# Residual stage after the mixing and MLP branches: gain multiply of the last output tile, and its ordering with the squares and PSUM reads

A Trainium2 kernel in raw Bass, reviewed for correctness before it was run.

## The reference

~~~python
import jax, jax.numpy as jnp
from jax import lax
import numpy as np
D_MODEL = 2048
BATCH = 1
SEQ = 256
DEPTH = 1
GRID_W = 64
MIX_WIDTH = D_MODEL
CONV_WIDTH = MIX_WIDTH // 2
NA_HEADS = 16
NA_HEAD_DIM = (MIX_WIDTH - CONV_WIDTH) // NA_HEADS
NA_WIDTH = NA_HEADS * NA_HEAD_DIM
CONV_KERNEL = 31
WIN_ROWS_MAX = 8
WIN_COLS = 16
D_FF = 4 * D_MODEL
IN_COLS = 2 * CONV_WIDTH + 3 * NA_WIDTH
RMS_EPS = 1e-6
LN_EPS = 1e-5
NEG_INF = -1e30
def rms_norm(x, g):
    xf = x.astype(jnp.float32)
    y = xf * lax.rsqrt(jnp.mean(xf * xf, axis=-1, keepdims=True) + RMS_EPS)
    return (y * g.astype(jnp.float32)).astype(x.dtype)
def layer_norm(x, g, b):
    xf = x.astype(jnp.float32)
    mu = jnp.mean(xf, axis=-1, keepdims=True)
    xc = xf - mu
    var = jnp.mean(xc * xc, axis=-1, keepdims=True)
    y = xc * lax.rsqrt(var + LN_EPS) * g.astype(jnp.float32) + b.astype(jnp.float32)
    return y.astype(x.dtype)
def conformer_conv_group(a, gate, w_dw, b_dw, ln_g, ln_b):
    u = a * jax.nn.sigmoid(gate)
    u = lax.conv_general_dilated(
        u, w_dw[:, None, :].astype(u.dtype),
        window_strides=(1,),
        padding=[(CONV_KERNEL // 2, CONV_KERNEL // 2)],
        dimension_numbers=("NWC", "WIO", "NWC"),
        feature_group_count=CONV_WIDTH,
    ) + b_dw.astype(u.dtype)
    return jax.nn.silu(layer_norm(u, ln_g, ln_b))
def neighbourhood_attention_group(q, k, v, rpb):
    B, T, _ = q.shape
    rows = T // GRID_W
    kr = min(WIN_ROWS_MAX, rows)
    r = np.arange(rows)
    c = np.arange(GRID_W)
    row_start = np.clip(r - kr // 2, 0, rows - kr)
    row_idx = row_start[:, None] + np.arange(kr)[None, :]
    col_start = np.clip(c - WIN_COLS // 2, 0, GRID_W - WIN_COLS)
    col_mask = (c[None, :] >= col_start[:, None]) & (c[None, :] < col_start[:, None] + WIN_COLS)
    dr = row_idx - r[:, None] + (WIN_ROWS_MAX - 1)
    dc = np.clip(c[None, :] - c[:, None], -(WIN_COLS - 1), WIN_COLS - 1) + (WIN_COLS - 1)
    bias = rpb[:, dr[:, None, :, None], dc[None, :, None, :]].astype(jnp.float32)
    def to_grid(t):
        return t.reshape(B, rows, GRID_W, NA_HEADS, NA_HEAD_DIM)
    qg, kg, vg = to_grid(q), to_grid(k), to_grid(v)
    k_rows = kg[:, row_idx]
    v_rows = vg[:, row_idx]
    s = jnp.einsum("brwhd,brkvhd->bhrwkv", qg, k_rows,
                   preferred_element_type=jnp.float32) * (NA_HEAD_DIM ** -0.5)
    s = jnp.where(col_mask[:, None, :], s + bias, NEG_INF)
    p = jax.nn.softmax(s.reshape(B, NA_HEADS, rows, GRID_W, kr * GRID_W), axis=-1)
    p = p.reshape(s.shape).astype(v.dtype)
    o = jnp.einsum("bhrwkv,brkvhd->brwhd", p, v_rows)
    return o.reshape(B, T, NA_WIDTH)
def first_inputs(seed: int = 0) -> dict:
    key = jax.random.key(seed)
    ks = jax.random.split(key, 16)
    f32 = jnp.float32
    x = jax.random.normal(ks[0], (BATCH, SEQ, D_MODEL), f32)
    w_in = jax.random.normal(ks[1], (DEPTH, D_MODEL, IN_COLS), f32) * D_MODEL ** -0.5
    w_dw = jax.random.normal(ks[2], (DEPTH, CONV_KERNEL, CONV_WIDTH), f32) * CONV_KERNEL ** -0.5
    b_dw = jax.random.normal(ks[3], (DEPTH, CONV_WIDTH), f32) * 0.01
    conv_ln_g = 1.0 + 0.05 * jax.random.normal(ks[4], (DEPTH, CONV_WIDTH), f32)
    conv_ln_b = 0.01 * jax.random.normal(ks[5], (DEPTH, CONV_WIDTH), f32)
    rpb = 0.02 * jax.random.normal(ks[6], (DEPTH, NA_HEADS, 2 * WIN_ROWS_MAX - 1, 2 * WIN_COLS - 1), f32)
    w_out = jax.random.normal(ks[7], (DEPTH, MIX_WIDTH, D_MODEL), f32) * MIX_WIDTH ** -0.5
    w_up = jax.random.normal(ks[8], (DEPTH, D_MODEL, D_FF), f32) * D_MODEL ** -0.5
    w_down = jax.random.normal(ks[9], (DEPTH, D_FF, D_MODEL), f32) * D_FF ** -0.5
    pre_mix_g = 1.0 + 0.05 * jax.random.normal(ks[10], (DEPTH, D_MODEL), f32)
    post_mix_g = 1.0 + 0.05 * jax.random.normal(ks[11], (DEPTH, D_MODEL), f32)
    pre_mlp_g = 1.0 + 0.05 * jax.random.normal(ks[12], (DEPTH, D_MODEL), f32)
    post_mlp_g = 1.0 + 0.05 * jax.random.normal(ks[13], (DEPTH, D_MODEL), f32)
    return {"x": x, "w_in": w_in, "w_dw": w_dw, "b_dw": b_dw, "conv_ln_g": conv_ln_g,
            "conv_ln_b": conv_ln_b, "rpb": rpb, "w_out": w_out, "w_up": w_up, "w_down": w_down,
            "pre_mix_g": pre_mix_g, "post_mix_g": post_mix_g, "pre_mlp_g": pre_mlp_g,
            "post_mlp_g": post_mlp_g}
def first_block(x, w_in, w_dw, b_dw, conv_ln_g, conv_ln_b, rpb, w_out, w_up, w_down,
              pre_mix_g, post_mix_g, pre_mlp_g, post_mlp_g):
    splits = [CONV_WIDTH, 2 * CONV_WIDTH, 2 * CONV_WIDTH + NA_WIDTH, 2 * CONV_WIDTH + 2 * NA_WIDTH]
    for l in range(DEPTH):
        h = rms_norm(x, pre_mix_g[l])
        proj = h @ w_in[l]
        a, gate, q, k, v = jnp.split(proj, splits, axis=-1)
        yc = conformer_conv_group(a, gate, w_dw[l], b_dw[l], conv_ln_g[l], conv_ln_b[l])
        ya = neighbourhood_attention_group(q, k, v, rpb[l])
        mix = jnp.concatenate([yc, ya], axis=-1) @ w_out[l]
        x = x + rms_norm(mix, post_mix_g[l])
        h = rms_norm(x, pre_mlp_g[l])
        f = jnp.square(jax.nn.relu(h @ w_up[l])) @ w_down[l]
        x = x + rms_norm(f, post_mlp_g[l])
    return x
MLA_HEADS = 16
Q_LORA = 512
KV_LORA = 512
QK_NOPE = 128
QK_ROPE = 64
V_HEAD = 128
QK_HEAD = QK_NOPE + QK_ROPE
ROPE_THETA = 10000.0
Q_BLOCK = 128
SGU_WIDTH = D_MODEL
SGU_GROUPS = 8
SGU_GROUP_DIM = SGU_WIDTH // SGU_GROUPS
CHUNK = 128
PEER_HEADS = 8
N_KEYS = 128
N_EXPERTS = N_KEYS * N_KEYS
PEER_TOPK = 16
KEY_DIM = 128
TOKEN_BLOCK = 128
EPS = 1e-6
OFF_CQ = Q_LORA
OFF_CKV = OFF_CQ + KV_LORA
OFF_KPE = OFF_CKV + QK_ROPE
OFF_SGU = OFF_KPE + 2 * SGU_WIDTH
IN_COLS_2 = OFF_SGU + 2 * D_MODEL
def rmsnorm(x, g):
    xf = x.astype(jnp.float32)
    r = lax.rsqrt(jnp.mean(xf * xf, axis=-1, keepdims=True) + EPS)
    return (xf * r).astype(x.dtype) * g
def layernorm(x, g, b):
    xf = x.astype(jnp.float32)
    mu = jnp.mean(xf, axis=-1, keepdims=True)
    var = jnp.mean(jnp.square(xf - mu), axis=-1, keepdims=True)
    return ((xf - mu) * lax.rsqrt(var + EPS)).astype(x.dtype) * g + b
def rope(x, positions):
    d = x.shape[-1]
    freqs = ROPE_THETA ** (-jnp.arange(0, d, 2, dtype=jnp.float32) / d)
    ang = positions.astype(jnp.float32)[..., None] * freqs
    cos = jnp.cos(ang)[:, :, None, :].astype(x.dtype)
    sin = jnp.sin(ang)[:, :, None, :].astype(x.dtype)
    x1, x2 = x[..., : d // 2], x[..., d // 2 :]
    return jnp.concatenate([x1 * cos - x2 * sin, x1 * sin + x2 * cos], axis=-1)
def causal_block_attention(q, k, v):
    B, S, H, Dq = q.shape
    Dv = v.shape[-1]
    nb = S // Q_BLOCK
    qb = q.reshape(B, nb, Q_BLOCK, H, Dq).transpose(1, 0, 2, 3, 4)
    key_pos = jnp.arange(S)
    scale = Dq ** -0.5
    def one_block(args):
        q_blk, blk = args
        s = jnp.einsum("bqhd,bkhd->bhqk", q_blk, k).astype(jnp.float32) * scale
        q_pos = blk * Q_BLOCK + jnp.arange(Q_BLOCK)
        mask = q_pos[:, None] >= key_pos[None, :]
        s = jnp.where(mask[None, None], s, -jnp.inf)
        p = jax.nn.softmax(s, axis=-1).astype(v.dtype)
        return jnp.einsum("bhqk,bkhd->bqhd", p, v)
    o = lax.map(one_block, (qb, jnp.arange(nb)))
    return o.transpose(1, 0, 2, 3, 4).reshape(B, S, H * Dv)
def mla_branch(c_q, c_kv, k_pe, positions, g_q_a, w_uq, g_kv_a, w_ukv):
    B, S, _ = c_q.shape
    q = jnp.einsum("bsr,rhd->bshd", rmsnorm(c_q, g_q_a), w_uq)
    q = jnp.concatenate([q[..., :QK_NOPE], rope(q[..., QK_NOPE:], positions)], axis=-1)
    kv = jnp.einsum("bsr,rhd->bshd", rmsnorm(c_kv, g_kv_a), w_ukv)
    k_nope, v = kv[..., :QK_NOPE], kv[..., QK_NOPE:]
    k_pe = rope(k_pe[:, :, None, :], positions)
    k = jnp.concatenate([k_nope, jnp.broadcast_to(k_pe, (B, S, MLA_HEADS, QK_ROPE))], axis=-1)
    return causal_block_attention(q, k, v)
def sgu_branch(z, ln_g, ln_b, w_spatial, b_spatial):
    z = jax.nn.gelu(z)
    u, v = z[..., :SGU_WIDTH], z[..., SGU_WIDTH:]
    v = layernorm(v, ln_g, ln_b)
    B, S, _ = v.shape
    vg = v.reshape(B, S // CHUNK, CHUNK, SGU_GROUPS, SGU_GROUP_DIM)
    w = w_spatial * jnp.tril(jnp.ones((CHUNK, CHUNK), dtype=w_spatial.dtype))[None]
    mixed = jnp.einsum("gts,bcsgd->bctgd", w, vg) + b_spatial.T[None, None, :, :, None]
    return u * mixed.reshape(B, S, SGU_WIDTH)
def peer_ffn(h, w_pq, peer_keys, peer_u, peer_v):
    B, S, D = h.shape
    q = jnp.einsum("bsd,dhk->bshk", h, w_pq).reshape(B, S, PEER_HEADS, 2, KEY_DIM)
    sub = jnp.einsum("bshpk,hpnk->bshpn", q, peer_keys).astype(jnp.float32)
    s, i = lax.top_k(sub, PEER_TOPK)
    cand = (s[..., 0, :, None] + s[..., 1, None, :]).reshape(B, S, PEER_HEADS, PEER_TOPK * PEER_TOPK)
    cidx = (i[..., 0, :, None] * N_KEYS + i[..., 1, None, :]).reshape(B, S, PEER_HEADS, PEER_TOPK * PEER_TOPK)
    top_s, pos = lax.top_k(cand, PEER_TOPK)
    idx = jnp.take_along_axis(cidx, pos, axis=-1)
    gate = jax.nn.softmax(top_s, axis=-1).astype(h.dtype)
    nt = (B * S) // TOKEN_BLOCK
    hb = h.reshape(nt, TOKEN_BLOCK, D)
    ib = idx.reshape(nt, TOKEN_BLOCK, PEER_HEADS, PEER_TOPK)
    gb = gate.reshape(nt, TOKEN_BLOCK, PEER_HEADS, PEER_TOPK)
    def one_block(args):
        x_blk, i_blk, g_blk = args
        u = jnp.take(peer_u, i_blk, axis=0)
        a = jax.nn.gelu(jnp.einsum("td,thkd->thk", x_blk, u)) * g_blk
        v = jnp.take(peer_v, i_blk, axis=0)
        return jnp.einsum("thk,thkd->td", a, v)
    return lax.map(one_block, (hb, ib, gb)).reshape(B, S, D)
def second_inputs(seed: int = 0) -> dict:
    key = jax.random.key(seed)
    ks = jax.random.split(key, 24)
    f32 = jnp.float32
    nrm = lambda k, shape, scale: jax.random.normal(k, shape, f32) * scale
    gain = lambda k, shape: 1.0 + 0.05 * jax.random.normal(k, shape, f32)
    L = DEPTH
    x = jax.random.normal(ks[0], (BATCH, SEQ, D_MODEL), f32)
    offsets = jax.random.randint(ks[1], (BATCH, 1), 0, 4096, dtype=jnp.int32)
    positions = offsets + jnp.arange(SEQ, dtype=jnp.int32)[None, :]
    return {
        "x": x,
        "positions": positions,
        "g_norm1": gain(ks[2], (L, D_MODEL)),
        "w_in": nrm(ks[3], (L, D_MODEL, IN_COLS_2), D_MODEL ** -0.5),
        "g_q_a": gain(ks[4], (L, Q_LORA)),
        "w_uq": nrm(ks[5], (L, Q_LORA, MLA_HEADS, QK_HEAD), Q_LORA ** -0.5),
        "g_kv_a": gain(ks[6], (L, KV_LORA)),
        "w_ukv": nrm(ks[7], (L, KV_LORA, MLA_HEADS, QK_NOPE + V_HEAD), KV_LORA ** -0.5),
        "sgu_ln_g": gain(ks[8], (L, SGU_WIDTH)),
        "sgu_ln_b": nrm(ks[9], (L, SGU_WIDTH), 0.02),
        "w_spatial": nrm(ks[10], (L, SGU_GROUPS, CHUNK, CHUNK), CHUNK ** -0.5),
        "b_spatial": gain(ks[11], (L, SGU_GROUPS, CHUNK)),
        "b_gate": nrm(ks[12], (L, 2 * D_MODEL), 0.01),
        "w_out": nrm(ks[13], (L, D_MODEL, D_MODEL), D_MODEL ** -0.5),
        "g_norm2": gain(ks[14], (L, D_MODEL)),
        "w_peer_q": nrm(ks[15], (L, D_MODEL, PEER_HEADS, 2 * KEY_DIM), D_MODEL ** -0.5),
        "peer_keys": nrm(ks[16], (L, PEER_HEADS, 2, N_KEYS, KEY_DIM), KEY_DIM ** -0.5),
        "peer_u": nrm(ks[17], (L, N_EXPERTS, D_MODEL), D_MODEL ** -0.5),
        "peer_v": nrm(ks[18], (L, N_EXPERTS, D_MODEL), PEER_HEADS ** -0.5),
        "g_final": gain(ks[19], (D_MODEL,)),
    }
def second_block(x, positions, g_norm1, w_in, g_q_a, w_uq, g_kv_a, w_ukv, sgu_ln_g, sgu_ln_b,
              w_spatial, b_spatial, b_gate, w_out, g_norm2, w_peer_q, peer_keys, peer_u,
              peer_v, g_final):
    for l in range(DEPTH):
        h = rmsnorm(x, g_norm1[l])
        proj = h @ w_in[l]
        c_q = proj[..., :OFF_CQ]
        c_kv = proj[..., OFF_CQ:OFF_CKV]
        k_pe = proj[..., OFF_CKV:OFF_KPE]
        z_sgu = proj[..., OFF_KPE:OFF_SGU]
        gates = jax.nn.sigmoid(proj[..., OFF_SGU:] + b_gate[l])
        o_a = mla_branch(c_q, c_kv, k_pe, positions, g_q_a[l], w_uq[l], g_kv_a[l], w_ukv[l])
        o_b = sgu_branch(z_sgu, sgu_ln_g[l], sgu_ln_b[l], w_spatial[l], b_spatial[l])
        merged = gates[..., :D_MODEL] * o_a + gates[..., D_MODEL:] * o_b
        x = x + merged @ w_out[l]
        h2 = rmsnorm(x, g_norm2[l])
        x = x + peer_ffn(h2, w_peer_q[l], peer_keys[l], peer_u[l], peer_v[l])
    return rmsnorm(x, g_final)
def setup_inputs(seed=0):
    out = dict(first_inputs(seed))
    for name, value in second_inputs(seed + 1).items():
        if name != "x":
            out[name + "_2"] = value
    return out
def reference(
    x, w_in, w_dw, b_dw, conv_ln_g, conv_ln_b, rpb, w_out, w_up, w_down, pre_mix_g, post_mix_g,
    pre_mlp_g, post_mlp_g, positions_2, g_norm1_2, w_in_2, g_q_a_2, w_uq_2, g_kv_a_2, w_ukv_2,
    sgu_ln_g_2, sgu_ln_b_2, w_spatial_2, b_spatial_2, b_gate_2, w_out_2, g_norm2_2, w_peer_q_2,
    peer_keys_2, peer_u_2, peer_v_2, g_final_2,
):
    x = first_block(
        x, w_in, w_dw, b_dw, conv_ln_g, conv_ln_b, rpb, w_out, w_up, w_down, pre_mix_g,
        post_mix_g, pre_mlp_g, post_mlp_g,
    )
    return second_block(
        x, positions_2, g_norm1_2, w_in_2, g_q_a_2, w_uq_2, g_kv_a_2, w_ukv_2, sgu_ln_g_2,
        sgu_ln_b_2, w_spatial_2, b_spatial_2, b_gate_2, w_out_2, g_norm2_2, w_peer_q_2,
        peer_keys_2, peer_u_2, peer_v_2, g_final_2,
    )
_drawn_inputs = setup_inputs
def setup_inputs(seed=0):
    import zlib
    import numpy as np
    out = dict(_drawn_inputs(seed))
    spreads = {}
    factors = {'b_dw': 3.148,
     'conv_ln_b': 4.581,
     'rpb': 6.706,
     'g_norm1_2': 2.685,
     'g_q_a_2': 8.0,
     'g_kv_a_2': 5.564,
     'sgu_ln_g_2': 5.312,
     'sgu_ln_b_2': 26.381,
     'b_spatial_2': 3.853,
     'b_gate_2': 22.818,
     'g_norm2_2': 8.0}
    for name, (base, spread) in spreads.items():
        noise = np.random.default_rng([zlib.crc32(name.encode()), seed]).standard_normal(out[name].shape)
        drawn = base * np.exp(spread * noise) if base else spread * noise
        out[name] = __import__('jax').numpy.asarray(drawn.astype(out[name].dtype))
    for name, factor in factors.items():
        out[name] = (out[name] * factor).astype(out[name].dtype)
    return out
~~~

## The kernel before

This version failed with a data race:

~~~text
PsumBankConflict: PSUM bank conflict (core 0): DVE READ(ps) and the earlier Activation READ(ps) both use PSUM bank 2, partitions 0-31, and nothing orders them: the earlier instruction is Activation instruction #283 and engine DVE is only synchronized with Activation instructions through #281. Two engines may not access one 2048-byte PSUM bank within the same 32-partition quadrant at the same time, reads included and whether or not their bytes overlap (here partitions 0-127 on Activation and 0-127 on DVE): the bank is one single-ported RAM per partition and the hardware does not arbitrate. On trn2 the NEFF runs to completion and NRT reports TRAINIUM_NC_ERROR_TYPE_PSUM_COLLISION (NRT_EXEC_COMPLETED_WITH_ERR, code 1004), a colliding read can return corrupted data and a colliding Activation or DVE write is mostly dropped; measured for every pairing of a PE write, an Activation read or write and a DVE read or write in one block, clean across quadrants and across banks. Order the two with a semaphore wait, or put them on different banks. (neuron-cc's scheduler fences such pairs, in a pass concourse does not run; Tile serializes the accesses to each PSUM bank.)
Prior Instruction I-3885 : ACT Activation wait:S[outs_free]>=30 out=[dt.float32@square_junk_76_set:[[1024, 128], [1, 512]], dt.float32@small_51_set+19:[[64, 128], [1, 1]]] in=[dt.float32@ps_set+1024:[[4096, 128], [1, 512]], 0, 1, 0] func=ActivationFunctionType.Square  update:S[last_tile_squared_7]++1
[cut]
~~~

Parts that the change does not touch are left out, as marked.

~~~python
from contextlib import ExitStack
import concourse.bass as bass
import numpy as np
from concourse import mybir
F32 = mybir.dt.float32
F32R = mybir.dt.float32r
I32 = mybir.dt.int32
U32 = mybir.dt.uint32
U8 = mybir.dt.uint8
ACT = mybir.ActivationFunctionType
ALU = mybir.AluOpType
AX = mybir.AxisListType
P = 128
T = 256
NH = T // P
D = 2048
DC = D // P
CW = D // 2
CC = CW // P
TAPS = 31
PADT = T + TAPS - 1
HEADS, HD = 16, 64
GRID_W, WR, WC = 64, 8, 16
ROWS = T // GRID_W
FF = 4 * D
QUARTERS = FF // D
LORA, NOPE, ROPE, VH = 512, 128, 64, 128
QK = NOPE + ROPE
LC = LORA // P
GROUPS, GD = 8, 256
PH, NKEYS, TOPK = 8, 128, 16
PICKS = PH * TOPK
RING = 4
KPE_W = 256
GR = 8
NEG = -1e30
C_ID, C_NA, C_CAUSAL, C_TRIL, C_FREQ, C_IOTA = 0, 128, 384, 512, 640, 672
C_KEPT = 688
C_ALL = 800
VECS = [("pre_mix_g", DC), ("pre_mlp_g", DC), ("g_norm1_2", DC), ("g_norm2_2", DC), ("conv_ln_g", CC),
        ("conv_ln_b", CC), ("b_dw", CC), ("g_q_a_2", LC), ("g_kv_a_2", LC), ("b_spatial_2", GROUPS)]
VEC_AT = {}
# ... lines 43 to 46 left out
VEC_ROWS = _at
# ... lines 48 to 73 left out
class Core:
    def __init__(self, nc, ctx):
# ... lines 76 to 81 left out
        def sem(name):
            return ctx.enter_context(nc.semaphore(name))
# ... lines 84 to 94 left out
        self.ps = ctx.enter_context(nc.psum_tensor("ps", [P, 8, 512], F32))
# ... lines 96 to 113 left out
    def new(self, *names):
        self.stage += 1
        sems = [self.nc.alloc_semaphore(f"{n}_{self.stage}") for n in names]
        self.past += sems
        return sems
    def clear_semaphores(self):
# ... lines 120 to 128 left out
        for s in self.past:
            self.nc.release_semaphore(s)
# ... lines 131 to 156 left out
    def multiply_slab(self, pe, tile, i, out, th, tl, chunk, start, stop, w=512, low_chunk=None):
# ... lines 158 to 170 left out
        last.then_inc(self.slabs_used, 1)
def multiply_last_slab(core, pe, tile, i, out, th, tl, chunk, first_half_done):
    mm = core.nc.tensor.matmul
    for half in range(NH):
        for k in range(4):
# ... lines 176 to 182 left out
            last = mm(o, lo, wh, start=False, stop=k == 3)
        last.then_inc(core.slabs_used if half else first_half_done, 1)
def tile_view(w, col, width=512):
    rows = w.rearrange("(s c p) n -> s p c n", c=4, p=P)
# ... lines 187 to 326 left out
def residual_tile_stage(core, block, branch, eps, gain_name, junk, nexts=None, evacuate=None, next_w=512):
# ... lines 328 to 333 left out
    def bank(c):
        return core.ps[:, 4 + c % 4, 0:T]
    def gain(c):
        return core.v(gain_name, c)
    def cols(q):
# ... lines 339 to 383 left out
    def _(act):
        def high(q):
            for c in range(4 * q, 4 * q + 4):
                act.wait_ge(x_turned, c + 5)
                nc.scalar.activation(core.th[:, c, :], bank(c), ACT.Copy, scale=gain(c)).then_inc(x_high, 1)
        def high_first(half):
            o = slice(half * P, (half + 1) * P)
            for c in range(4):
                act.wait_ge(x_turned, 4 * half + c + 1)
                nc.scalar.activation(core.th[:, c, o], bank(c)[:, o], ACT.Copy, scale=gain(c)).then_inc(x_high, 1)
        def root(half):
            act.wait_ge(mean_ready, half + 1)
# ... lines 396 to 404 left out
        root(0)
        branch.square(act, 1)
        high_first(0)
        core.split_high_part(act, base, 1, 0)
# ... lines 409 to 426 left out
    def _(dve):
        step = Steps(dve, steps)
        def mean(sums):
            step(nc.vector.tensor_reduce(ms, sums.rearrange("p (h q) -> p h q", h=NH), AX.X, ALU.add))
            nc.vector.tensor_scalar(ms, ms, 1.0 / D, eps, ALU.mult, ALU.add).then_inc(mean_ready, 1)
        def branch_mean(half):
            dve.wait_ge(branch.squared, half + 1)
            mine = ms[:, half:half + 1]
            step(nc.vector.tensor_reduce(mine, parts[:, 4 * half:4 * half + 4], AX.X, ALU.add))
            nc.vector.tensor_scalar(mine, mine, 1.0 / D, eps, ALU.mult, ALU.add).then_inc(mean_ready, 1)
        def branch_factor(half):
            dve.wait_ge(rooted, half + 1)
            newton_root(nc, step, *(z[:, half:half + 1] for z in (ms, rf, tmp)))
        def add(q, halves=range(NH)):
            for half in halves:
                nc.vector.scalar_tensor_tensor(out=x[:, half, cols(q)], in0=branch.gained[:, half, cols(q)],
                                               scalar=rf[:, half:half + 1], in1=x[:, half, cols(q)],
                                               op0=ALU.mult, op1=ALU.add).then_inc(x_ready, 1)
        def low(q):
            for c in range(4 * q, 4 * q + 4):
                dve.wait_ge(x_high, c + 5)
                nc.vector.scalar_tensor_tensor(out=core.tl[:, c, :], in0=bank(c), scalar=gain(c),
                                               in1=core.th[:, c, :].bitcast(F32), op0=ALU.mult,
                                               op1=ALU.subtract).then_inc(x_low, 1)
        def low_first(half):
            o = slice(half * P, (half + 1) * P)
            for c in range(4):
                dve.wait_ge(x_high, 4 * half + c + 1)
                nc.vector.scalar_tensor_tensor(out=core.tl[:, c, o], in0=bank(c)[:, o], scalar=gain(c),
                                               in1=core.th[:, c, o].bitcast(F32), op0=ALU.mult,
                                               op1=ALU.subtract).then_inc(x_low, 1)
        branch.read_first(dve)
        branch_mean(0)
        branch_factor(0)
        dve.wait_ge(*branch.gained_before)
        add(0, (0,))
        branch.read_second(dve)
        if branch.mean_early:
            branch_mean(1)
        low_first(0)
        if not branch.mean_early:
            branch_mean(1)
        branch_factor(1)
        add(0, (1,))
        low_first(1)
        branch.gain_last(dve)
        for q in range(1, 4):
            if q == 3:
                dve.wait_ge(*branch.gained_last)
            add(q)
            core.split_low(dve, base, q)
            low(q)
        core.split_low(dve, base + 1, 0, next_w)
        dve.wait_ge(x_sums, 2 * 4)
        mean(parts_x)
        dve.wait_ge(rooted, 3)
        newton_root(nc, step, ms, core.factor, tmp)
    core.tiles += 1
    core.outs += 1
def mlp_stage(core, block, w_up, w_down, gain_row, gains, total, gained, nexts, scratch, junk):
    nc, base, outs = core.nc, core.tiles - 1, core.outs - 1
    parts = core.small[:, 16:24]
    up_rows = w_up.rearrange("(s c p) n -> s p c n", c=4, p=P)
    down_rows = w_down.rearrange("(s c p) n -> s p c n", c=4, p=P)
    NT = D // 512
    done, core.ahead, LAST = RING + core.ahead, 1, QUARTERS - 1
    def up(q, n):
        return lambda i: up_rows[i, :, :, bass.ds(q * D + n * 512, 512)]
    def down(q, n):
        return lambda i: down_rows[q * 4 + i, :, :, n * 512:(n + 1) * 512]
    with ExitStack() as local:
        core.local = local
        cleared, squared, turned, f_high, f_low, gains_in, added, summed, scaled = core.new(
            "cleared", "squared", "turned", "f_high", "f_low", "gain_rows_in", "quarters_added", "squares_summed",
            "branch_scaled")
        first_half_done, last_read, last_squared = core.new("first_half_done", "last_tile_read", "last_tile_squared")
        fh, fl, relu, square = core.scratch(scratch, ("fh", [P, DC, T], F32R), ("fl", [P, DC, T], F32R),
                                            ("relu", [P, 2, NH, 512]), ("square", [P, 2, NH, 512]))
        @block.sync
        def _(sp):
            sp.dma_start(gains[:], gain_row.partition_broadcast(P)).then_inc(gains_in, 16)
            def quarter(q, last):
                for n in range(1, NT):
# ... lines 510 to 548 left out
        def _(act):
# ... lines 550 to 555 left out
            def high(q, n):
                for half in range(NH):
                    act.wait_ge(turned, q * (2 * NT) + 2 * n + half + 1)
                    nc.scalar.copy(fh[:, 4 * n:4 * n + 4, half * P:(half + 1) * P],
                                   core.ps[:, 4 + half, :].rearrange("p (j t) -> p j t", j=4)).then_inc(f_high, 1)
            def square(n):
                act.wait_ge(core.outs_free, (LAST * (2 * NT) + outs + NT + n) * 2 + 6)
                for half in range(NH):
# ... lines 564 to 585 left out
        def _(pool):
            nc.gpsimd.memset(total[:], 0.0).then_inc(cleared, 1)
            with pool.Fori(0, QUARTERS) as q:
                for n in range(NT):
                    pool.wait_ge(core.outs_free, (q * (2 * NT) + (outs + n)) * 2 + 6)
                    for half in range(NH):
                        r = relu[:, n % 2, half, :]
                        nc.gpsimd.tensor_tensor(square[:, n % 2, half, :], r, r, ALU.mult).then_inc(squared, 1)
        @block.vector
        def _(dve):
            nc.vector.memset(core.small[:, 62:63], 0.0).then_inc(f_low, 2)
            def read_out(q, n):
                tile = q * (2 * NT) + (base + NT + n)
                dve.wait_ge(core.slabs_used, tile * RING + (RING + 2))
                for half in range(NH):
                    o = total[:, half, n * 512:(n + 1) * 512]
                    nc.vector.tensor_tensor(o, core.ps[:, 2 * (n % 2) + half, :], o, ALU.add).then_inc(core.outs_free, 1)
            def low(q, n):
# ... lines 604 to 608 left out
            def scale(n):
                dve.wait_ge(core.outs_free, (LAST * (2 * NT) + outs + NT + n) * 2 + 6)
                for half in range(NH):
                    c = slice(n * 512, (n + 1) * 512)
                    nc.vector.tensor_tensor(gained[:, half, c], total[:, half, c], gains[:, c], ALU.mult).then_inc(scaled, 1)
            def first_tile(q, last_quarter):
                for i in range(RING):
# ... lines 616 to 621 left out
                        if n * RING + i >= done:
                            core.split_low(dve, q * (2 * NT) + (base + n), i)
                        if i == 0 and n > NT:
                            read_out(q, n - 1 - NT)
                        if i == 2 and n <= NT:
                            low(q, n - 1)
                        if last and i == 1 and n > NT:
                            scale(n - 1 - NT)
            dve.wait_ge(cleared, 1)
            others(0, done)
            first_tile(1, 0)
            with dve.Fori(1, LAST) as q:
                others(q)
                first_tile(q + 1, q)
            dve.wait_ge(gains_in, 16)
            others(LAST, last=True)
            core.split_low(dve, base + QUARTERS * 2 * NT, 0)
    last_tile, last_outs = base + QUARTERS * 2 * NT - 1, outs + QUARTERS * 2 * NT - 1
    end = slice((NT - 1) * 512, NT * 512)
    def last_square(act, half):
        act.wait_ge(last_read, half + 1)
        act.wait_ge(summed, 2 * NT - 2)
        nc.scalar.activation(junk[:, half, :], total[:, half, end], ACT.Square,
                             accum_out=parts[:, 4 * half + NT - 1:4 * half + NT]).then_inc(last_squared, 1)
    def read_half(half):
        o = total[:, half, end]
        return nc.vector.tensor_tensor(o, core.ps[:, 2 * ((NT - 1) % 2) + half, :], o, ALU.add)
    def read_first(dve):
        dve.wait_ge(first_half_done, 1)
        read_half(0).then_inc(last_read, 1)
    def read_second(dve):
        dve.wait_ge(core.slabs_used, last_tile * RING + (RING + 2))
        read_half(1).then_inc(last_read, 1)
    def gain_last(dve):
        dve.wait_ge(last_read, 2)
        nc.vector.memset(core.small[:, 62:63], 0.0).then_inc(core.outs_free, 2)
        for half in range(NH):
            nc.vector.tensor_tensor(gained[:, half, end], total[:, half, end], gains[:, end], ALU.mult).then_inc(scaled, 1)
    branch = Branch()
    branch.square, branch.read_first, branch.read_second, branch.gain_last = last_square, read_first, read_second, gain_last
    branch.squared, branch.gained, branch.mean_early = last_squared, gained, False
    branch.gained_before, branch.gained_last = (scaled, 2 * NT - 2), (scaled, 2 * NT)
    core.tiles += QUARTERS * 2 * NT - 1
    core.outs += QUARTERS * 2 * NT - 1
    return branch
def load_biases(sp, rpb, bias, biases_in, n):
    row, k = n // ROWS, n % ROWS
    half, r = row // (P // GRID_W), row % (P // GRID_W)
    src = bass.AP(rpb.tensor, (WR - 1 + k - row) * (2 * WC - 1) + WC - GRID_W,
                  [[1, GRID_W], [(2 * WR - 1) * (2 * WC - 1), HEADS], [1, GRID_W]])
    dst = bias[r * GRID_W:(r + 1) * GRID_W, :, half, k * GRID_W:(k + 1) * GRID_W]
    sp.dma_start(dst, src).then_inc(biases_in[half], 16)
IN_TILES, MIX_TILES, PAIR_TILES = 10, 14, 8
EVEN_BY_ACT = 10
IN_SLABS, MIX_SLABS = IN_TILES * RING, MIX_TILES * RING
TAPS_FROM, TAPS_EACH = 8, 10
def mixing_slab(s):
    if s < IN_SLABS:
        return s // RING, s % RING
    j = s - IN_SLABS
    if j < 8:
        return IN_TILES + j // 2 % 2, 2 * (j // 4) + j % 2
    return IN_TILES + j // RING, j % RING
def last_mixing_slab(t):
    return max(s for s in range(MIX_SLABS) if mixing_slab(s)[0] == t)
def mixing_source(w_in, w_out, s):
    t, r = mixing_slab(s)
    if t < PAIR_TILES:
        at = (0 if t < 4 else 2 * CW) + t % 4 * T
        return tile_view(w_in, at, T)(r), tile_view(w_in, at + CW, T)(r)
    if t < IN_TILES:
        return tile_view(w_in, 4 * CW + (t - 8) * 512)(r)
    return tile_view(w_out, (t - IN_TILES) * 512)(r)
def mixing_stage(core, block, ins, nexts, b):
    nc, base, outs, x = core.nc, core.tiles, core.outs, core.x
    w_in, w_out, rpb, gain_row = (ins[n][0] for n in ("w_in", "w_out", "rpb", "post_mix_g"))
    core.ahead = 1
    const_in, rows_in, taps_in, x_in, rows_turned, rows_copied, taps_turned, taps_copied = core.new(
        "const_in", "rows_in", "taps_in", "x_in", "rows_turned", "rows_copied", "taps_turned", "taps_copied")
    x_turned, x_high, x_low, x_sums, mean_ready, x_rooted, factored = core.new(
        "x_turned", "x_high", "x_low", "x_sums", "mean_ready", "x_rooted", "factor_steps")
    ms, tmp, x_parts = core.small[:, 0:2], core.small[:, 4:6], core.small[:, 24:32]
    scale, side = HD ** -0.5, (TAPS - 1) // 2
    (upper_biases_in, lower_biases_in, windows_made, gates_ready, pads, ones_in, gated_turned, gated_laid, taps) = core.new(
        "upper_biases_in", "lower_biases_in", "windows_made", "gates_ready", "pads", "ones_in", "gated_turned", "gated_laid",
        "taps_done")
    (mean, centred, squared, var, var_in, rooted, normed, sig, affine, silu, c_high, c_low, stat_steps) = core.new(
        "mean", "centred", "squared", "var", "var_in", "rooted", "normed", "sigmoid", "affine", "silu_ready", "conv_high",
        "conv_low", "stat_steps")
    (qk_turned, qk_laid, scored, masked, peaked, exps, inverted, evened, evened_act, probs_turned, probs_laid, mixed, a_high, a_low) = core.new(
        "qk_turned", "qk_laid", "scored", "masked", "peaks_ready", "exps_ready", "inverted", "probs_even", "probs_even_by_act", "probs_turned",
        "probs_laid", "mixed", "attended_high", "attended_low")
    gains_in, summed, scaled = core.new("gain_rows_in", "squares_summed", "branch_scaled")
    first_half_done, last_squared, last_scaled = core.new("first_half_done", "last_tile_squared", "last_tile_scaled")
    biases_in = (upper_biases_in, lower_biases_in)
    parts = core.small[:, 16:24]
    work = [(c, k) for c0 in range(0, CC, 2) for k in range(TAPS) for c in (c0, c0 + 1)]
    taps_slabs = -(-len(work) // TAPS_EACH)
    laid_at = [TAPS_FROM + (2 * TAPS * (p + 1) - 1) // TAPS_EACH for p in range(CC // 2)]
    MEAN, VAR, ROOT = b.stat[:, 0, :], b.stat[:, 1, :], b.stat[:, 2, :]
    MIX_BANKS = (5, 4, 6, 7)
    def evacuated(t):
        return core.outs_free, (t + outs) * 2 + 6
    def used(t):
        return core.slabs_used, base * RING + last_mixing_slab(t) + 3
    def bank(t, half):
        return core.ps[:, 2 * (t % 2) + half, :]
    def chunks(z, g):
        return z[:, 4 * g:4 * g + 4, :]
    def mix_bank(g):
        return core.ps[:, MIX_BANKS[g], :].rearrange("p (c t) -> p c t", c=2)
    def cols(t):
        return slice((t - IN_TILES) * 512, (t - IN_TILES + 1) * 512)
    def x_bank(c):
        return core.ps[:, 4 + c % 4, 0:T]
    def x_gain(c):
        return core.v("pre_mix_g", c)
    def head_biases(h):
        m = b.bias[:, h]
        return bass.AP(m.tensor, m.offset + GRID_W - 1, [list(m.ap[0]), [GRID_W, NH * ROWS], [-1, GRID_W]])
    @block.sync
    def _(sp):
        def some_biases(n0, n):
            for k in range(n0, n0 + n):
                load_biases(sp, rpb, b.bias, biases_in, k)
        sp.dma_start(core.const[:], ins["shape_constants"][:, 0:C_KEPT]).then_inc(const_in, 16)
        sp.dma_start(x[:], ins["x"][0].rearrange("(h p) d -> p h d", p=P)).then_inc(x_in, 16)
        sp.wait_ge(x_in, 16)
        sp.wait_ge(rows_in, 16 * len(VECS))
        for s in range(RING):
            core.load_slab(sp, lambda i: mixing_source(w_in, w_out, s), 0, s, first=True)
        some_biases(0, ROWS)
        for s in range(RING, MIX_SLABS):
            core.load_slab(sp, lambda i: mixing_source(w_in, w_out, s), base + s // RING, s % RING)
            if s < 2 * RING:
                some_biases(ROWS + 2 * (s - RING), 2)
            elif s < 3 * RING:
                some_biases(2 * ROWS + s - RING, 1)
            if s == IN_SLABS + RING:
                sp.wait_ge(silu, 2)
                sp.dma_start(b.gains[:], gain_row.partition_broadcast(P)).then_inc(gains_in, 16)
        for i in range(RING):
            core.load_slab(sp, nexts, base + MIX_TILES, i)
# ... lines 765 to 785 left out
    def _(pe):
# ... lines 787 to 813 left out
        def turn_gated(t):
            pe.wait_ge(*evacuated(t))
            pe.wait_ge(gated_laid, t)
            for c in range(2):
# ... lines 818 to 821 left out
        def turn_heads(u):
            pe.wait_ge(*evacuated(4 + u // 2))
            pe.wait_ge(gated_laid, 4)
            pe.wait_ge(qk_laid, 2 * u)
# ... lines 826 to 847 left out
        def weigh_values(g):
            pe.wait_ge(*evacuated(8 + g // 2))
            pe.wait_ge(probs_laid, 4 * g + 4)
            if g == 0:
# ... lines 852 to 913 left out
    def _(act):
# ... lines 915 to 968 left out
        def exponents(h):
            act.wait_ge(peaked, h + 1)
            for half in range(NH):
                nc.scalar.activation(b.s[:, h % 2, half, :], b.s[:, h % 2, half, :], ACT.Exp,
                                     bias=b.peak[:, h % 2, half:half + 1],
                                     accum_out=b.total[:, h, half:half + 1]).then_inc(exps, 1)
        def even(h):
            act.wait_ge(inverted, h + 1)
# ... lines 977 to 991 left out
        def attended_high(g):
            act.wait_ge(mixed, g + 1)
            nc.scalar.copy(core.th[:, CC + 2 * g:CC + 2 * g + 2, :], mix_bank(g)).then_inc(a_high, 1)
        def square(t, half):
            if t > IN_TILES or half == 0:
                act.wait_ge(summed, t - IN_TILES)
            n = 4 * half + t - IN_TILES
            return nc.scalar.activation(b.junk[:, half, :], bank(t, half), ACT.Square, accum_out=parts[:, n:n + 1])
        def sums(t):
            act.wait_ge(*used(t))
            if t > IN_TILES:
                act.wait_ge(core.outs_free, (t + outs) * 2 + 4)
            square(t, 1).then_inc(summed, 1)
            act.wait_ge(scaled, t - IN_TILES + 1)
            square(t, 0).then_inc(core.outs_free, 1)
        for s in range(MIX_SLABS):
            core.paired = min(s // RING + 1, PAIR_TILES)
# ... lines 1009 to 1052 left out
    def _(dve):
# ... lines 1054 to 1064 left out
        def x_factor():
# ... lines 1066 to 1070 left out
            newton_root(nc, step, ms, core.factor, tmp)
        nc.vector.memset(core.small[:, 8:9], 0.0).then_inc(core.slabs_used, 2)
        nc.vector.memset(core.small[:, 9:10], 0.0).then_inc(core.outs_free, 4)
        dve.wait_ge(rows_turned, 1)
        nc.vector.tensor_copy(core.vec[:], core.ps[:, 0, 0:VEC_ROWS]).then_inc(rows_copied, 1)
# ... lines 1076 to 1109 left out
        def even(h):
            dve.wait_ge(exps, 2 * h + 2)
            nc.vector.reciprocal(b.inverse[:, h, :], b.total[:, h, :]).then_inc(inverted, 1)
            if h < EVEN_BY_ACT:
                return
# ... lines 1115 to 1154 left out
        def branch_scale(t):
            if t == IN_TILES:
                dve.wait_ge(gains_in, 16)
            dve.wait_ge(*used(t))
            tt(b.mix[:, 0, cols(t)], bank(t, 0), b.gains[:, cols(t)], ALU.mult).then_inc(scaled, 1)
            dve.wait_ge(summed, t - IN_TILES + 1)
            tt(b.mix[:, 1, cols(t)], bank(t, 1), b.gains[:, cols(t)], ALU.mult).then_inc(core.outs_free, 1)
        for s in range(MIX_SLABS):
            if s in (0, 2, 3):
# ... lines 1164 to 1180 left out
            if 23 <= s < 23 + HEADS:
                mask_and_peak(s - 23)
            if TAPS_FROM <= s < TAPS_FROM + taps_slabs:
                some_taps((s - TAPS_FROM) * TAPS_EACH, min((s - TAPS_FROM + 1) * TAPS_EACH, len(work)))
            if s == laid_at[-1] + 2:
                centre()
            if s == laid_at[-1] + 4:
                deviation()
            if s == laid_at[-1] + 5:
                norm()
                scale_conv()
            if s == 39:
                swish()
            if s == 41:
                attended_low(0)
            if 41 <= s < 44:
                attended_low(s - 40)
            if s in (47, 49, 53):
                branch_scale({47: 10, 49: 11, 53: 12}[s])
        core.split_low(dve, base + MIX_TILES, 0)
    LAST_TILE = MIX_TILES - 1
    def last_square(act, half):
        if half == 0:
            act.wait_ge(first_half_done, 1)
            act.wait_ge(*evacuated(LAST_TILE - 1))
        else:
            act.wait_ge(*used(LAST_TILE))
        n = 4 * half + LAST_TILE - IN_TILES
        nc.scalar.activation(b.junk[:, half, :], bank(LAST_TILE, half), ACT.Square,
                             accum_out=parts[:, n:n + 1]).then_inc(last_squared, 1)
    def gain_half(half):
        return nc.vector.tensor_tensor(b.mix[:, half, cols(LAST_TILE)], bank(LAST_TILE, half), b.gains[:, cols(LAST_TILE)],
                                       ALU.mult)
    def read_first(dve):
        dve.wait_ge(first_half_done, 1)
        dve.wait_ge(*evacuated(LAST_TILE - 1))
        gain_half(0).then_inc(last_scaled, 1)
    def gain_last(dve):
        dve.wait_ge(last_scaled, 1)
        gain_half(1).then_inc(core.outs_free, 2)
    branch = Branch()
    branch.square, branch.read_first, branch.read_second, branch.gain_last = last_square, read_first, lambda dve: None, gain_last
    branch.squared, branch.gained, branch.mean_early = last_squared, b.mix, True
    branch.gained_before = evacuated(LAST_TILE - 1)
    core.tiles += MIX_TILES
    core.outs += MIX_TILES
    branch.gained_last = core.outs_free, core.outs * 2 + 4
    return branch
def rotate(nc, step, x1, x2, cos, sin, t1, t2):
    tt = nc.vector.tensor_tensor
    step(tt(t1, x1, sin, ALU.mult))
    step(tt(t2, x2, sin, ALU.mult))
    step(tt(x1, x1, cos, ALU.mult))
    step(tt(x2, x2, cos, ALU.mult))
    step(tt(x1, x1, t2, ALU.subtract))
    step(tt(x2, x2, t1, ALU.add))
def latent_hooks(core, lat, ch, cl, kr, cos, sin, positions, junk, few):
    nc = core.nc
    two_pi = 6.283185307179586
    c1 = 6.28125
    c2 = float(np.float32(two_pi - c1))
    c2 = float(np.float32(int(c2 * 2 ** 22) / 2 ** 22))
    c3 = float(np.float32(two_pi - c1 - c2))
    magic = 12582912.0
    outs = core.outs
    (pos_in, sums, mean_ready, rooted, done, scaled, turned, high, low, angles, tables, kr_ready, kr_turned,
     kr_read) = core.new(
        "pos_in", "sums_ready", "mean_ready", "rooted", "dve_done", "normed", "turned", "high", "low",
        "angles", "tables", "kr_ready", "kr_turned", "kr_read")
    squares, = core.scratch(junk, ("junk", [P, 4, LORA]))
    pos_i, pos, ang, turns, r_sin, r_cos, t1, t2 = core.scratch(
        few, ("pos_i", [P, NH], I32), ("pos", [P, NH]), ("ang", [P, NH, 32]), ("turns", [P, NH, 32]),
        ("r_sin", [P, NH, 32]), ("r_cos", [P, NH, 32]), ("t1", [P, NH, 32]), ("t2", [P, NH, 32]))
    ms, rf, tmp = core.small[:, 0:4], core.small[:, 4:8], core.small[:, 8:12]
    freq = core.const[:, C_FREQ:C_FREQ + 32]
    def bank(c):
# ... lines 1257 to 1281 left out
    def by_vector(dve, slab, step=[]):
# ... lines 1283 to 1288 left out
        if slab == 3:
            for j in range(4):
                nc.vector.tensor_scalar(latent(j), latent(j), rf[:, j:j + 1], None, ALU.mult).then_inc(scaled, 1)
        if slab == 4:
            dve.wait_ge(pos_in, 16)
# ... lines 1294 to 1317 left out
        if slab == 12:
            dve.wait_ge(tables, 2)
            k = lat[:, :, 2 * LORA:]
            rotate(nc, step, k[:, :, 0:32], k[:, :, 32:64], cos[:], sin[:], t1[:], t2[:])
            nc.vector.memset(core.small[:, 62:63], 0.0).then_inc(kr_ready, 1)
    def by_tensor(pe, slab):
        if 5 <= slab < 9:
            pe.wait_ge(scaled, 4)
            for c in (2 * slab - 10, 2 * slab - 9):
                if c >= 4:
# ... lines 1328 to 1338 left out
UQ_W = 384
# ... lines 1340 to 1347 left out
ROTATED_FROM, ROTATED_HEADS = 10, 8
ROTATIONS = NH * HEADS // ROTATED_HEADS
def latent_dense(core, block, source, ch, cl, q, kv, nexts, mix, cos, sin, t1_at, t2_at):
# ... lines 1351 to 1388 left out
    def _(dve):
        step = Steps(dve, rotating)
        def rotate_heads(n):
# ... lines 1392 to 1394 left out
            rotate(nc, step, heads[:, :, NOPE:NOPE + 32], heads[:, :, NOPE + 32:], c, s_, t1[:], t2[:])
            nc.vector.memset(core.small[:, 62:63], 0.0).then_inc(rotated, 1)
        for s in range(16):
            if s >= split:
# ... lines 1399 to 1409 left out
def sgu_hooks(core, u, v, w, g_rows, b_rows, w_in, g_in, b_in, scratch):
# ... lines 1411 to 1457 left out
    def by_vector(dve, slab, step=[]):
# ... lines 1459 to 1481 left out
        if 5 <= slab < 9:
            for g in (2 * slab - 10, 2 * slab - 9):
                for half in range(NH):
                    o = v[:, half, columns(g)]
                    nc.vector.scalar_tensor_tensor(out=o, in0=o, scalar=rf[:, half:half + 1], in1=g_rows[:, columns(g)],
                                                   op0=ALU.mult, op1=ALU.mult).then_inc(scaled, 1)
            for g in (2 * slab - 10, 2 * slab - 9):
                dve.wait_ge(scaled, 2 * g + 2)
                o = v[:, :, columns(g)]
                nc.vector.tensor_tensor(o, o, b_rows[:, columns(g)].unsqueeze(1).broadcast_to([P, NH, GD]),
# ... lines 1492 to 1497 left out
def gates_and_heads_stage(core, block, source, b_gate, q, kv, kr, rotated, masks, ob, nexts, scratch, few, z_th, z_tl):
# ... lines 1499 to 1506 left out
    with ExitStack() as local:
# ... lines 1508 to 1542 left out
        def read_out_of(dve, t):
            dve.wait_ge(b_in[t % 2], t // 2 * 16 + 16)
            dve.wait_ge(core.slabs_used, (t + base) * RING + (RING + 2))
            if 0 < t <= tiles:
                dve.wait_ge(scaled, t)
            elif t:
                dve.wait_ge(merged, t - tiles)
# ... lines 1550 to 1553 left out
        def merge_of(dve, t):
# ... lines 1555 to 1557 left out
            if t < tiles:
                nc.vector.tensor_tensor(mine, mine, g[:], ALU.mult).then_inc(scaled, 1)
            else:
                dve.wait_ge(normed, 2 * HEADS)
                gate = g[:].rearrange("p a (h k) -> p a h k", k=VH)
                heads = kv[:].rearrange("p a (h two k) -> p a h two k", two=2, k=VH)[:, :, 4 * c:4 * c + 4, 0, :]
                for half in range(NH):
                    nc.vector.tensor_tensor(gate[:, half], gate[:, half], heads[:, half], ALU.mult).then_inc(scaled, 1)
                dve.wait_ge(scaled, tiles + NH * (c + 1))
                nc.vector.tensor_tensor(mine, mine, g[:], ALU.add).then_inc(merged, 1)
        after.read_out_last = lambda dve: read_out_of(dve, n - 1)
# ... lines 1569 to 1642 left out
        def _(act):
            def step(k):
# ... lines 1645 to 1651 left out
                if 0 <= h < HEADS:
                    act.wait_ge(peaked, h + 1)
                    for half, (at, m) in enumerate(spans):
                        nc.scalar.activation(s[:, at:at + m], s[:, at:at + m], ACT.Exp, bias=peak[:, half:half + 1],
                                             accum_out=total[:, h, half:half + 1]).then_inc(exps, 1)
                h = k - 3
                if 0 <= h < HEADS:
# ... lines 1659 to 1682 left out
        def _(dve):
            def step(k):
# ... lines 1685 to 1698 left out
                if 0 <= h < HEADS:
                    dve.wait_ge(exps, 2 * h + 2)
                    nc.vector.reciprocal(inverse[:, h, :], total[:, h, :]).then_inc(inverted, 1)
            for slab in range(slabs + 1):
                if slab >= split:
# ... lines 1704 to 1750 left out
PICK_PARTS = (best_keys, best_pairs, experts_of_pairs)
EARLY_UNITS = 4
PICK_DOTS = 128
LATE_DOT = 232
PE_ROWS = tuple(range(4, 118, 4))
PE_LAG = 7
# ... lines 1757 to 1760 left out
def out_and_queries_stage(core, block, w_out, w_queries, gain_rows, keys_in_dram, x_home, peer_u, p, z, z_th, z_tl):
# ... lines 1762 to 1764 left out
    ms, tmp, parts = core.small[:, 0:2], core.small[:, 4:6], core.small[:, 16:24]
    def gain(c):
        return core.v("g_norm2_2", c)
    def source(t):
        return tile_view(w_out, t * W) if t < 4 else tile_view(w_queries, (t - 4) * W)
    with ExitStack() as local:
# ... lines 1771 to 1784 left out
        def _(sp):
            for t in range(1, 8):
                for i in range(RING):
                    core.load_slab(sp, source(t), base + t, i)
                if t == 4:
                    sp.wait_ge(core.slabs_used, (base + 4) * RING + 2)
                    sp.dma_start(p.gains[:], gain_rows.partition_broadcast(P)).then_inc(gains_in, 16)
                    sp.dma_start(p.keys[:], keys_in_dram).then_inc(keys_in, 16)
                if t == 5:
# ... lines 1794 to 1861 left out
        def _(act):
            def high(q):
                for c in range(4 * q, 4 * q + 4):
                    act.wait_ge(x_turned, c + 1)
                    nc.scalar.activation(p.th[:, c, :], bank(c), ACT.Copy, scale=gain(c)).then_inc(x_high, 1)
            def squares(q):
                act.wait_ge(core.outs_free, (q + outs) * 2 + 6)
# ... lines 1869 to 1980 left out
def peer_stage(core, block, p, peer_u, peer_v, counts, gain, out):
    nc = core.nc
    UNITS, KB, SLOTS, HALF = NH * PH, 1024, 6, D // 2
    v_rows = peer_v.rearrange("(a b) d -> a b d", a=NKEYS)
    v_pieces = peer_v.rearrange("e (c n) -> (e c) n", c=2)
    with ExitStack() as local:
# ... lines 1987 to 2043 left out
        def _(sp):
# ... lines 2045 to 2051 left out
            for m in range(SLOTS, NKEYS):
                sp.wait_ge(slab_used, m - SLOTS + 1)
                sp.dma_start(slabs[:, m % SLOTS], v_rows[:, m, 0:HALF]).then_inc(slab_in[m % SLOTS], 16)
                if m == NKEYS // 2:
                    sp.dma_start(left[:], rows_out[:, :, 0:HALF]).then_inc(x_back, 16)
                    sp.dma_start(gains[:], gain.partition_broadcast(P)).then_inc(gain_in, 16)
            for half in range(NH):
                for part in range(2):
# ... lines 2060 to 2080 left out
        def _(dve):
# ... lines 2082 to 2103 left out
            def index_pieces():
# ... lines 2105 to 2107 left out
                for half in range(NH):
                    nc.vector.tensor_scalar(piece_at[half], piece_f[half], 2.0, 1.0, ALU.mult, ALU.add).then_inc(
                        pieces_indexed, 1)
            nc.vector.memset(core.small[:, 60:61], 0.0).then_inc(freed, GR)
            nc.vector.memset(core.small[:, 61:62], 0.0).then_inc(hot_used, 8)
            nc.vector.memset(core.small[:, 62:63], 0.0).then_inc(read, 2)
            dve.wait_ge(p.scores_out, 2 * 4)
            parts_left = 3 * (UNITS - EARLY_UNITS)
# ... lines 2116 to 2175 left out
            for half in range(NH):
# ... lines 2177 to 2182 left out
                for part in range(2):
                    at = slice(part * D // 2, (part + 1) * D // 2)
                    nc.vector.scalar_tensor_tensor(out=result[:, half, at], in0=both_sides[part][:, half, :], scalar=rf[:, mine],
                                                   in1=gains[:, at], op0=ALU.mult, op1=ALU.mult).then_inc(normed, 1)
        @block.tensor
        def _(pe):
# ... lines 2189 to 2206 left out
            def slab(m):
                pe.wait_ge(slab_in[m % SLOTS], m // SLOTS * 16 + 16)
                for half in range(NH):
# ... lines 2210 to 2212 left out
                    if half == NH - 1 or m == NKEYS - 1:
                        end.then_inc(slab_used, 1)
            def turn_row(src, banks_read):
                if banks_read:
# ... lines 2217 to 2250 left out
        def _(act):
# ... lines 2252 to 2334 left out
            exponentiate(1)
            nc.scalar.activation(core.small[:, 60:61], turned_keys[:, 0, 0:1], ACT.Gelu_apprx_tanh).then_inc(distant, 1)
            hot_columns(0)
            hot_columns(4)
            gelu(1)
            copy_weight(1)
            for at in range(0, P, 4):
                read_tokens(at)
                if at + 8 < P:
                    hot_columns(at + 8)
            nc.scalar.activation(core.small[:, 60:61], core.ident[:, 0:1], ACT.Sqrt).then_inc(distant, 1)
            act.wait_ge(slab_used, 80)
            for half in range(NH):
# ... lines 2348 to 2359 left out
def build(nc, ins, out):
    with ExitStack() as ctx:
        core = Core(nc, ctx)
        KB = 1024
# ... lines 2364 to 2478 left out
_INS = ["x", "w_in", "w_dw", "b_dw", "conv_ln_g", "conv_ln_b", "rpb", "w_out", "w_up", "w_down", "pre_mix_g",
# ... lines 2480 to 2482 left out
def kernel(**inputs):
# ... lines 2484 to 2489 left out
    for name in _INS:
# ... lines 2491 to 2495 left out
        ins[name] = nc.dram_tensor(f"in_{name}", a.shape, _mybir.dt.from_np(a.dtype), kind="ExternalInput").ap()
    arrays["shape_constants"] = shape_constants()
    ins["shape_constants"] = nc.dram_tensor("shape_constants", (P, C_ALL), F32, kind="ExternalInput").ap()
    for name in ("peer_u_2", "peer_v_2"):
        assert ins[name].shape[0] == 1
    out = nc.dram_tensor("out", (1, T, D), F32, kind="ExternalOutput").ap()
# ... lines 2502 to 2505 left out
~~~

## The change

The last output tile of each branch is handled in two token halves so that its tail overlaps the residual add and the first tile of the next matmul. The change gives each branch one per-half hook, `branch.gain(dve, half)`, called directly after `branch_mean(half)`. In the mixing branch the Vector engine therefore multiplies a PSUM bank by the gains only after the Scalar engine has squared that bank. `outs_free` then rises by one per half, and the `last_tile_scaled` semaphore is no longer needed.

~~~diff
--- before.py
+++ after.py
@@ -456,21 +456,23 @@
                                                in1=core.th[:, c, o].bitcast(F32), op0=ALU.mult,
                                                op1=ALU.subtract).then_inc(x_low, 1)
         branch.read_first(dve)
         branch_mean(0)
+        branch.gain(dve, 0)
         branch_factor(0)
         dve.wait_ge(*branch.gained_before)
         add(0, (0,))
         branch.read_second(dve)
         if branch.mean_early:
             branch_mean(1)
+            branch.gain(dve, 1)
         low_first(0)
         if not branch.mean_early:
             branch_mean(1)
+            branch.gain(dve, 1)
         branch_factor(1)
         add(0, (1,))
         low_first(1)
-        branch.gain_last(dve)
         for q in range(1, 4):
             if q == 3:
                 dve.wait_ge(*branch.gained_last)
             add(q)
@@ -651,15 +653,15 @@
         read_half(0).then_inc(last_read, 1)
     def read_second(dve):
         dve.wait_ge(core.slabs_used, last_tile * RING + (RING + 2))
         read_half(1).then_inc(last_read, 1)
-    def gain_last(dve):
-        dve.wait_ge(last_read, 2)
-        nc.vector.memset(core.small[:, 62:63], 0.0).then_inc(core.outs_free, 2)
-        for half in range(NH):
-            nc.vector.tensor_tensor(gained[:, half, end], total[:, half, end], gains[:, end], ALU.mult).then_inc(scaled, 1)
+    def gain(dve, half):
+        dve.wait_ge(last_read, half + 1)
+        if half:
+            nc.vector.memset(core.small[:, 62:63], 0.0).then_inc(core.outs_free, 2)
+        nc.vector.tensor_tensor(gained[:, half, end], total[:, half, end], gains[:, end], ALU.mult).then_inc(scaled, 1)
     branch = Branch()
-    branch.square, branch.read_first, branch.read_second, branch.gain_last = last_square, read_first, read_second, gain_last
+    branch.square, branch.read_first, branch.read_second, branch.gain = last_square, read_first, read_second, gain
     branch.squared, branch.gained, branch.mean_early = last_squared, gained, False
     branch.gained_before, branch.gained_last = (scaled, 2 * NT - 2), (scaled, 2 * NT)
     core.tiles += QUARTERS * 2 * NT - 1
     core.outs += QUARTERS * 2 * NT - 1
@@ -711,9 +713,9 @@
     (qk_turned, qk_laid, scored, masked, peaked, exps, inverted, evened, evened_act, probs_turned, probs_laid, mixed, a_high, a_low) = core.new(
         "qk_turned", "qk_laid", "scored", "masked", "peaks_ready", "exps_ready", "inverted", "probs_even", "probs_even_by_act", "probs_turned",
         "probs_laid", "mixed", "attended_high", "attended_low")
     gains_in, summed, scaled = core.new("gain_rows_in", "squares_summed", "branch_scaled")
-    first_half_done, last_squared, last_scaled = core.new("first_half_done", "last_tile_squared", "last_tile_scaled")
+    first_half_done, last_squared = core.new("first_half_done", "last_tile_squared")
     biases_in = (upper_biases_in, lower_biases_in)
     parts = core.small[:, 16:24]
     work = [(c, k) for c0 in range(0, CC, 2) for k in range(TAPS) for c in (c0, c0 + 1)]
     taps_slabs = -(-len(work) // TAPS_EACH)
@@ -1210,17 +1212,13 @@
                              accum_out=parts[:, n:n + 1]).then_inc(last_squared, 1)
     def gain_half(half):
         return nc.vector.tensor_tensor(b.mix[:, half, cols(LAST_TILE)], bank(LAST_TILE, half), b.gains[:, cols(LAST_TILE)],
                                        ALU.mult)
-    def read_first(dve):
-        dve.wait_ge(first_half_done, 1)
-        dve.wait_ge(*evacuated(LAST_TILE - 1))
-        gain_half(0).then_inc(last_scaled, 1)
-    def gain_last(dve):
-        dve.wait_ge(last_scaled, 1)
-        gain_half(1).then_inc(core.outs_free, 2)
+    def gain(dve, half):
+        gain_half(half).then_inc(core.outs_free, 1)
     branch = Branch()
-    branch.square, branch.read_first, branch.read_second, branch.gain_last = last_square, read_first, lambda dve: None, gain_last
+    branch.square, branch.gain = last_square, gain
+    branch.read_first = branch.read_second = lambda dve: None
     branch.squared, branch.gained, branch.mean_early = last_squared, b.mix, True
     branch.gained_before = evacuated(LAST_TILE - 1)
     core.tiles += MIX_TILES
     core.outs += MIX_TILES
~~~

## The check

The check is the build for the chip, then a run in the instruction-level simulator with its race detector on. The run must end, and the outputs must be finite and agree with the reference within bounds. The ways it can end:

A. it passes
B. a data race: two accesses to the same memory (SBUF, PSUM or DRAM) that nothing orders, a PSUM bank conflict among them
C. a semaphore race: a wait that different increments can meet, or an increment or clear that is not ordered with a wait and can change what the wait sees
D. deadlock or hang: instructions wait on each other for ever, whether the build finds the cycle, the simulator stops, or the run times out
E. NaN or inf turns up in an output or on the way
F. wrong values: finite, but they differ from the reference by more than the check allows
G. a read of memory that was never written or still holds another tile's data, or an access out of bounds
H. the build refuses the kernel: no space, an operand or instruction that the hardware rules do not allow, or a check of the builder such as low-precision accumulation
I. the chip stops the program with an error

## The review, before the run

**PSUM banks of the last mixing tile (the reported conflict).** `LAST_TILE` is 13, so `bank(13, half)` is bank 2 for half 0 and bank 3 for half 1.
- PE writes bank 2 and raises `first_half_done`. `last_square(act, 0)` waits for that and for `evacuated(12)`, reads bank 2 and raises `last_squared`.
- DVE now reads bank 2 in `gain(dve, 0)`, after `dve.wait_ge(branch.squared, half + 1)` in `branch_mean(0)`. ACT's read is therefore ordered before DVE's read.
- The direct DVE wait on `first_half_done` is gone. PE still reaches DVE through ACT, because ACT waits on it before raising `last_squared`.
- Bank 3 follows the same chain: `used(13)`, then the square, then `squared >= 2`, then `gain_half(1)`.
- While DVE reads bank 2, ACT may read bank 3 and PE may write bank 3. Those are different banks.

**`outs_free` in mixing.** Let X = (12 + outs)·2 + 6.
- The two increments of tile 12 come from ACT `square(12, 0)` and DVE `branch_scale(12)`.
- `last_square(act, 0)` waits for X before raising `last_squared`, so `gain(0)` cannot add its increment early and stand in for tile 12. The value goes X, X+1, X+2.
- The old code added 2 at once. The total is the same, and `gained_last` is `core.outs * 2 + 4` after `core.outs += 14`, which is X+2.
- The later wait on `gained_before` (X) comes after `gain(0)` in program order. Both increments it depends on are already ordered before it.
- When X+2 frees banks 2 and 3, both ACT squares are transitively complete.

**`scaled` in the MLP branch.** `scale(0..2)` gives 6 increments, and `gain(0)` makes 7 before the wait for `2 * NT - 2` = 6. All of them are DVE instructions in one in-order queue, so the first six meet the wait. The SGU hook already issues four increments and then waits for the first two. The wait at `q == 3` is for 8, reached by `gain(1)`.

**MLP last tile.**
- `gain(dve, half)` waits `last_read >= half + 1`, which covers the same-engine read of `total` after its write.
- The memset adding 2 to `outs_free` runs only for half 1, after both PSUM reads. ACT squares `total` in SBUF, so ACT does not read banks 2 and 3 here.
- `gained[:, half, end]` is now written earlier, while PE may still be finishing the last tile. `scale(2)` already writes neighbouring columns during that same tile, so aliasing with `fh` or `fl` is unlikely.

**Each half called once.** For mixing, `mean_early` is True, so `gain(1)` runs before `low_first(0)`. For the MLP it runs after. The two `if` arms exclude each other.

**Deadlock.**
- In the visible code, ACT runs `root(0)` and then `branch.square(act, 1)` before `high_first(0)`.
- Mixing `square(1)` needs only PE's second half.
- MLP `square(1)` needs `read_second`, which DVE reaches after `add(0, (0,))`. Neither depends on the moved gain.

**Reads of `b.mix` and `gained`.** `add(0)` to `add(2)` use columns covered by `gained_before`. `add(3)` follows `gained_last`. Both are DVE waits on completion increments, so the same-engine read after write is fenced.

**Earlier `outs_free` release.** The final increment no longer implies that `low_first` is done. The transposes use banks 4–7 and have `x_turned`, `x_high` and `x_low`. The next tile has the other parity and uses banks 0 and 1. No visible wait relies on the old position.

**Names.** `def gain` in both branch builders shadows nothing visible, and `residual_tile_stage` calls its own `gain(c)` separately from `branch.gain`. The visible uses of `gain_last` and `last_scaled` are all replaced.

**Numerics.** Same operands, same operations; only the time of issue moves.

**Least trusted place.** The omitted PE and ACT code of the residual stage deserves the least trust. The earlier run stopped at the mixing tail, so that run did not exercise the half-by-half MLP tail or any later stage. A second unordered pair could have been hidden there.

Chances: A 0.80, B 0.08, C 0.04, D 0.03, E 0.01, F 0.02, G 0.01, H 0.01, I 0.00.

Forecast: A

## The result

The version passed the check. It also gave the right result on a Trainium2 chip.

## Why

**The conflict that stopped the version before.** The message names an Activation read and a DVE read of PSUM bank 2. The Activation instruction is a Square that waits `outs_free>=30` and sums into `small_51_set+19`. That matches `last_square(act, 0)` with `outs` = 0: `LAST_TILE` is 13, the bank is 2·(13 % 2) + 0 = 2, the wait is (12 + 0)·2 + 6 = 30, and the column is 16 + 3 = 19.

The old `read_first` waited for the same two things, `first_half_done` and `evacuated(LAST_TILE - 1)`, and then read the same bank. Both engines were released by the same events, and neither waited for the other.

**What orders the pair now.** `branch.gain(dve, 0)` follows `branch_mean(0)` on DVE. `branch_mean` begins with `dve.wait_ge(branch.squared, half + 1)`, and the Square itself raises `last_squared`. PE's write of the bank reaches DVE through the same chain, because the Square waits on `first_half_done`. So the DVE waits dropped with `read_first` were not needed. Half 1 has the same chain on bank 3.

Placing the call one line higher, before `branch_mean(0)`, would leave the pair unordered again (not run).

**The `outs_free` count in mixing.** Tile 12 brings it to 30. ACT waits for 30 before the Square of half 0, so `gain(dve, 0)` cannot add its 1 while 30 is still outstanding. The count goes 30, 31, 32. `branch.gained_last` waits for 14·2 + 4 = 32, so it is met only after both halves.

Keeping `then_inc(core.outs_free, 2)` on each half would reach 32 after half 0. That would announce bank 3 as free before its gain read (not run).

**The MLP tail.** `gain` is shared by name, but here it reads `total` in SBUF. Its first line is `dve.wait_ge(last_read, half + 1)`. In DVE code order, `branch.gain(dve, 0)` stands before `branch.read_second(dve)`, and `read_second` holds the increment that takes `last_read` to 2. The old wait, `dve.wait_ge(last_read, 2)`, kept in the new position would make DVE wait for its own later instruction and hang (not run). The change to `half + 1` avoids that.

The guard `if half:` keeps the memset's 2 increments of `outs_free` to one call, after both PSUM reads. Without it, the release would come after the first read and the total would be 2 too high (not run).

**The `scaled` count in the MLP.** `scale(0)` to `scale(2)` give 6, and `gain(dve, 0)` now makes 7 before the wait for 2·4 − 2 = 6. All the increments come from DVE in one queue, and the needed six were issued first. The wait for 8 at `q == 3` comes after `gain(dve, 1)`.

**What the evidence does not settle.** The failed run and the passing run differ by several edits at once. The tool text ties the failure to the bank 2 pair, but no run isolates the other edits. The placement of `gained` beside `fh` and `fl`, and much of the PE and ACT code, is in lines left out; only the pass covers them. No time is shown, so the cost of delaying the PSUM gain behind the Square is unknown.

## On a chip

A simulator pass by itself leaves open whether the chip sees any access overlap that the race detector does not model; the Trainium skill's page on PSUM says colliding engines raise an error there and can return wrong data. For this version the reported run on a Trainium2 chip gave the right result, which rests on that one statement. Nothing shown gives its speed.

## The review in hindsight

The forecast was right. The deciding step was "DVE now reads bank 2 in `gain(dve, 0)`, after `dve.wait_ge(branch.squared, half + 1)` in `branch_mean(0)`". It ties the reported pair to a wait on the Square's own increment. The review then checked that the dropped wait on `first_half_done` was still covered through ACT, and counted `outs_free` through X, X+1, X+2.

Two steps are weaker than the rest. On the earlier write of `gained`, the review says "aliasing with `fh` or `fl` is unlikely". That is a likelihood, not an ordering. The neighbouring writes by `scale(2)` support it, but the placement is in lines left out, so the review could not close it. The pass did.

The other is in the deadlock check. Its line "Neither depends on the moved gain" does not hold for the MLP: `read_second` now stands behind `branch.gain(dve, 0)` in the DVE queue, so the second Square comes after that gain. The gain waits for `last_read >= 1`, which `read_first` raises earlier in the same queue, so it adds no cycle.

The review checked the `last_read >= half + 1` wait only as a read-after-write fence. It did not say that the old threshold of 2 would have hung in the new position, which is a slip this move invites.

## What to carry to other kernels

When two engines read one PSUM bank, waiting for the same producer does not order them. Where they share a 32-partition quadrant, check that one waits, directly or through a chain of waits, for a semaphore that the other's own instruction raises. The tool message above shows that two reads are enough for a conflict. When a tail operation is split into halves and moved earlier, recompute each wait threshold for its new place in the queue, and check that the total of increments is unchanged and that no partial count frees a bank still to be read.
